# A change to a kernel

A Trainium2 kernel in Tile. Each change is traced through the code before it is run; then its result is given, and at the end why.

## The inputs

From the reference program:

~~~python
D_MODEL = 1024
BATCH = 1
SEQ = 1024
DEPTH = 2
DEC_BATCH = 8
DEC_SEQ = 1
PAST_LEN = 8192
PAGE_SIZE = 128
N_MIXERS = 2
N_CONV_LAYERS = (DEPTH + 1) // 2
N_RWKV_LAYERS = DEPTH // 2
N_META = 16
CONV_WIDTH = 31
CONV_BUF = CONV_WIDTH - 1
HEAD_SIZE = 64
N_HEADS = D_MODEL // HEAD_SIZE
D_FF = 4 * D_MODEL
DECAY_LORA = 64
AAA_LORA = 64
GATE_LORA = 128
RMS_EPS = 1e-6
LN_EPS = 1e-5
GN_EPS = 64e-5
L2_EPS = 1e-12
kernel_name = "hybrid_conformer_conv_rwkv7_step"
_drawn_inputs = setup_inputs
def setup_inputs(seed: int = 0) -> dict:
    key = jax.random.key(seed)
    ks = iter(jax.random.split(key, 64))
    D = D_MODEL
    NC = N_CONV_LAYERS
    NR = N_RWKV_LAYERS
    def nrm(shape, scale):
        return jax.random.normal(next(ks), shape, jnp.float32) * scale
    def uni(shape, lo, hi):
        return jax.random.uniform(next(ks), shape, jnp.float32, lo, hi)
    return {
        "x_prompt": nrm((BATCH, SEQ, D), 1.0),
        "x_sample": nrm((DEC_BATCH, DEC_SEQ, D), 1.0),
        "state_conv": nrm((NC, DEC_BATCH, CONV_BUF, D), 0.5),
        "state_shift": nrm((NR, DEC_BATCH, D), 1.0),
        "state_wkv": nrm((NR, DEC_BATCH, N_HEADS, HEAD_SIZE, HEAD_SIZE), 0.3),
        "meta_tokens": nrm((N_META, D), 1.0),
        "norm_mix": 1.0 + nrm((DEPTH, D), 0.05),
        "norm_mlp": 1.0 + nrm((DEPTH, D), 0.05),
        "norm_final": 1.0 + nrm((D,), 0.05),
        "conv_w_pw1": nrm((NC, D, 2 * D), D ** -0.5),
        "conv_b_pw1": nrm((NC, 2 * D), 0.02),
        "conv_w_dw": nrm((NC, CONV_WIDTH, D), CONV_WIDTH ** -0.5),
        "conv_b_dw": nrm((NC, D), 0.02),
        "conv_ln_g": 1.0 + nrm((NC, D), 0.05),
        "conv_ln_b": nrm((NC, D), 0.02),
        "conv_w_pw2": nrm((NC, D, D), D ** -0.5),
        "conv_b_pw2": nrm((NC, D), 0.02),
        "rwkv_x_mix": uni((NR, 6, D), 0.0, 1.0),
        "rwkv_w_r": nrm((NR, D, D), D ** -0.5),
        "rwkv_w_k": nrm((NR, D, D), D ** -0.5),
        "rwkv_w_v": nrm((NR, D, D), D ** -0.5),
        "rwkv_w_o": nrm((NR, D, D), D ** -0.5),
        "rwkv_w0": uni((NR, D), -3.0, 1.0),
        "rwkv_w1": nrm((NR, D, DECAY_LORA), 0.5 * D ** -0.5),
        "rwkv_w2": nrm((NR, DECAY_LORA, D), 0.5 * DECAY_LORA ** -0.5),
        "rwkv_a0": nrm((NR, D), 0.1),
        "rwkv_a1": nrm((NR, D, AAA_LORA), 0.5 * D ** -0.5),
        "rwkv_a2": nrm((NR, AAA_LORA, D), 0.5 * AAA_LORA ** -0.5),
        "rwkv_g1": nrm((NR, D, GATE_LORA), D ** -0.5),
        "rwkv_g2": nrm((NR, GATE_LORA, D), GATE_LORA ** -0.5),
        "rwkv_k_k": 0.85 + nrm((NR, D), 0.05),
        "rwkv_k_a": 1.0 + nrm((NR, D), 0.05),
        "rwkv_r_k": nrm((NR, N_HEADS, HEAD_SIZE), 0.1),
        "rwkv_gn_g": 1.0 + nrm((NR, D), 0.05),
        "rwkv_gn_b": nrm((NR, D), 0.02),
        "w_mlp_in": nrm((DEPTH, D, D_FF), D ** -0.5),
        "w_mlp_out": nrm((DEPTH, D_FF, D), D_FF ** -0.5),
    }
def setup_inputs(seed=0):
    import zlib
    import numpy as np
    out = dict(_drawn_inputs(seed))
    spreads = {}
    factors = {'conv_b_pw1': 2.681, 'conv_ln_b': 3.063, 'rwkv_gn_g': 3.55, 'rwkv_gn_b': 8.0}
    for name, (base, spread) in spreads.items():
        noise = np.random.default_rng([zlib.crc32(name.encode()), seed]).standard_normal(out[name].shape)
        drawn = base * np.exp(spread * noise) if base else spread * noise
        out[name] = __import__('jax').numpy.asarray(drawn.astype(out[name].dtype))
    for name, factor in factors.items():
        out[name] = (out[name] * factor).astype(out[name].dtype)
    return out
~~~

## The kernel

This version passes the check below. Parts that the changes do not touch are left out, as marked.

~~~python
# ... lines 1 to 5 stand in the diff
from concourse.masks import make_identity
F32 = mybir.dt.float32
F32R = mybir.dt.float32r
BF16 = mybir.dt.bfloat16
AF = mybir.ActivationFunctionType
ALU = mybir.AluOpType
AX = mybir.AxisListType
PSUM = bass.MemoryType.PSUM
P = 128
D = 1024
KT = D // P
DFF = 4096
META = 16
SEQ = 1024
DEC = 8
NP_TOK = META + SEQ
T = NP_TOK + DEC
CW = 31
CB = CW - 1
# ... lines 25 to 32 left out
G2 = [(16, 328), (344, 352), (696, 352)]
# ... lines 34 to 39 left out
def hybrid_step(tc, x_prompt, x_sample, state_conv, state_shift, state_wkv, meta_tokens,
# ... lines 41 to 49 left out
    ctx = ExitStack()
    with ctx:
        def pool(stack, name, bufs, **kw):
            return stack.enter_context(tc.tile_pool(name=name, bufs=bufs, reuse_waits="tile", **kw))
# ... lines 54 to 58 left out
        eps_t = consts.tile([P, 4], F32, name="eps_t")
# ... lines 60 to 103 left out
        def vec(name, i):
            c = col[name] + i
            return pvec[:, c:c + 1]
        cur = {}
        def open_tmp(stack, nmax, tag, bufs=3, stats=True, **kw):
            cur["n"] = cur["wide"] = nmax
            cur["tmp"] = pool(stack, f"tmp{tag}", bufs, **kw)
            if stats:
                cur["stat"] = pool(stack, f"stat{tag}", 1, **kw)
        def stat(name, tag, bufs, w=None):
            return cur["stat"].tile([P, w or cur["n"]], F32, name=name, tag=tag, bufs=bufs)
        def open_weights(stack, raw_bufs, bufs, tag):
            if raw_bufs:
                cur["raw"] = pool(stack, f"wraw{tag}", raw_bufs)
            cur["wsp"] = pool(stack, f"wsp{tag}", 1)
            cur["bufs"] = bufs
        kept_place = tc.keep_in_program_order
        def split(hi, lo, src, eng_lo):
            nc.scalar.copy(hi, src)
            return eng_lo.tensor_sub(lo, src, hi.bitcast(F32))
        def load_raw(src, shape, name):
            a, b = shape
            raw = cur["raw"].tile([P, 8 * P], F32, name=f"{name}_raw", tag="raw")
            nc.sync.dma_start(raw[:, :a * b].rearrange("p (a b) -> p a b", a=a), src)
            return raw
        def load_w(src, shape, name, eng_lo, tag="w", raw=None, keep=False):
# ... lines 130 to 138 stand in the diff
            step = 2 * P if eng_lo is nc.gpsimd else a * b
            for c in range(0, a * b, step):
                cs = slice(c, min(c + step, a * b))
                eng_lo.tensor_sub(lo[:, cs], raw[:, cs], hi[:, cs].bitcast(F32))
            v = lambda t: t[:, :a * b].rearrange("p (a b) -> p a b", a=a)
            return v(hi), v(lo)
        def col_src(w, m):
            return w[:, m * P:(m + 1) * P].rearrange("(k p) c -> p k c", p=P)
        def load_col(w, m, name, eng_lo, tag="w", keep=False):
            return load_w(col_src(w, m), (KT, P), name, eng_lo, tag, keep=keep)
        def blocks_of(raw):
            return raw.rearrange("p (a b) -> p a b", a=KT)
        def col_stream(cols, ahead):
            raws = {}
            for i in range(len(cols)):
                for j in range(i, min(i + ahead + 1, len(cols))):
                    if j not in raws:
                        raws[j] = load_raw(col_src(*cols[j][:2]), (KT, P), cols[j][2])
                yield blocks_of(raws.pop(i))
        def mm3(ps, w, act, first, last, onto=False):
# ... lines 159 to 165 stand in the diff
            ps = bank(f"ps_{name}")
            for k in range(KT):
                mm3(ps[:, :n], block_of(w, k), [tile_of(part, k)[:, :n] for part in act], k == 0, k == KT - 1)
                if fill and k == KT // 2 - 1:
                    fill()
            return ps
        def block_of(w, k):
            hi, lo = w[k // UK] if isinstance(w, list) else w
# ... lines 174 to 189 stand in the diff
            return [[pl.tile([P, nmax], F32R, name=f"{name}_{q}{k}", tag=f"act{q}{k}") for k in range(KT)] for q in "hl"]
        def new_act(pl, name, nmax, tag="act"):
            return (pl.tile([P, KT, nmax], F32R, name=f"{name}_h", tag=f"{tag}h"),
                    pl.tile([P, KT, nmax], F32R, name=f"{name}_l", tag=f"{tag}l"))
        def tt(name, tag):
            return cur["tmp"].tile([P, cur["n"]], F32, name=name, tag=tag)
        def mean_parts(src, n, name, square, tag="acc"):
            accs = []
            for i, eng in enumerate((nc.gpsimd, nc.vector)):
                acc = stat(f"acc_{name}{i}", f"{tag}{i}", 1)
                ks = range(i, KT, 2)
                for j, k in enumerate(ks):
                    if square:
                        d = tt(f"sq_{name}{k}", "t1") if j else acc
                        nc.scalar.activation(d[:, :n], src[:, k, :n], AF.Square)
                        d = d[:, :n]
                    else:
                        d = src[:, k, :n]
                    if j:
                        eng.tensor_add(acc[:, :n], acc[:, :n] if square or j > 1 else src[:, ks[0], :n], d)
                accs.append(acc)
            return accs
        def mean_bcast(accs, n, name):
            ps = bank(f"st_{name}", "x")
# ... lines 214 to 220 stand in the diff
                nc.scalar.activation(sq, src, AF.Square)
                i = k % len(engs)
                if k >= KT - 2:
                    out.append(sq)
                elif k < len(engs):
                    (out if own else first).append(sq)
# ... lines 227 to 233 stand in the diff
        def rstd_of(ps, n, eps_i, name, tag="rs", bufs=2):
            sd = stat(f"sd_{name}", "sd", 1)
            nc.scalar.activation(sd[:, :n], ps[:, :n], AF.Sqrt, bias=eps_t[:, eps_i:eps_i + 1])
            rs = stat(f"rs_{name}", tag, bufs)
            nc.vector.reciprocal(rs[:, :n], sd[:, :n])
            return rs
        def mlp_in(pl, hv, n, layer, name, sums):
            late = []
            def rs():
                if not late:
                    late.append(rstd_of(mean_bcast(sums, n, name), n, 0, name, "rsm", 2))
                return late[0]
            ah, al = (new_acts if layer else new_act)(pl, name, cur["wide"])
            if not layer:
                rs()
            for k in range(KT):
                g = vec("norm_mlp", layer * KT + k)
                hi, lo = tile_of(ah, k), tile_of(al, k)
                nc.scalar.activation(hi[:, :n], hv[:, k, :], AF.Copy, scale=g)
                nc.vector.scalar_tensor_tensor(lo[:, :n], hv[:, k, :], g, hi[:, :n].bitcast(F32),
                                               op0=ALU.mult, op1=ALU.subtract)
            return ah, al, rs
        def ranked(offset, gen):
            it = iter(gen)
            while True:
                with tc.high_priority(offset=offset):
                    try:
                        wait = next(it)
# ... lines 262 to 264 left out
        def filler(points, *streams):
            its = [(chain.from_iterable(gens), n) for gens, n in streams]
            seen = [0.0] * len(its)
            calls = [0]
            def fill():
                calls[0] += 1
                for i, (it, n) in enumerate(its):
                    while seen[i] < n * calls[0] / points:
                        seen[i] += next(it, n + 1)
            return fill, chain.from_iterable(it for it, _ in its)
        marks = {}
        MLP_POINTS = 6 * DFF // P
# ... lines 277 to 280 left out
        def mlp(layer, groups, lag, eng_w, eng_h, fill=None, done=None):
            w_in, w_out = w_mlp_in[layer], w_mlp_out[layer]
            nj = DFF // P
            hid = {}
# ... lines 285 to 291 left out
            def inp(j, w, group):
                gn, hv, n, ah, al, rs, hid_pool = group
                if j % 2 == 0:
                    hid[gn, j // 2] = [hid_pool.tile([P, 2, cur["wide"]], F32R, name=f"h{q}{layer}{gn}_{j}", tag=f"h{q}") for q in "hl"]
                hh, hl = hid[gn, j // 2]
# ... lines 297 to 303 left out
            def out(b, i, w, group):
                gn, hv, n, ah, al, rs, hid_pool = group
                hh, hl = hid[gn, b]
# ... lines 307 to 336 left out
            wo = list(load_out(nj // 2 - 1))
# ... lines 338 to 344 left out
        with ExitStack() as l0:
# ... lines 346 to 349 left out
            actp = [pool(l0, f"actp0{i}", 1) for i in range(2)]
# ... lines 351 to 362 left out
            def segments(g):
                c0, n = G0[g]
                out = []
                for c in range(0, n, P):
# ... lines 367 to 371 left out
                    lo, hi = max(a, META), min(b, NP_TOK)
# ... lines 373 to 395 left out
                st = cur["raw"].tile([P, D], F32, name=f"stg{i}", tag="raw")[:, :P]
# ... lines 397 to 406 left out
                wst = cur["raw"].tile([P, D], F32, name="wst", tag="raw")[:CW, :]
# ... lines 408 to 446 left out
            def pw1(g, act, fill, ready=()):
                n, npr = G0[g][1], prompt_of(g)
                ws = chain(ready, chain.from_iterable(pw1_weights(g, m) for m in range(len(ready) // 2, KT)))
# ... lines 450 to 464 left out
            def conv(g):
                n, ug = prompt_of(g), u[g]
                for pair in range(0, KT, 2):
                    ms = (pair, pair + 1)
                    acc = {m: psc.tile([P, 512], F32, name=f"cv{g}_{m}", tag="cv") for m in ms}
# ... lines 470 to 487 left out
            def conv_dec(c, c_col):
                sd = [decp.tile([P, D], F32, name=f"sdec{i}", tag="st", bufs=2)[:4 * CB, :] for i in range(2)]
# ... lines 490 to 525 left out
            MW = 6
# ... lines 527 to 529 left out
            def ln_silu(g):
# ... lines 531 to 550 left out
                rs = rstd_of(ps, n, 1, f"ln{g}")
# ... lines 552 to 568 left out
            def norm_out(g):
                c0, n = G0[g]
                hv = h[g][:, :, :n]
# ... lines 572 to 579 left out
                rs = mean_bcast(parts, n, f"d{g}")
                sd = stat(f"sd_d{g}", "sd", 1)
# ... lines 582 to 590 left out
            def post(g):
# ... lines 592 to 595 left out
                add, sums = square_sums(n, f"m0{g}", lambda k: u[g][:, k, :n], (nc.gpsimd, nc.vector), True)
                pw2(g, ln_act[g], add)
                hv = h[g][:, :, :n]
                ah, al, rs = mlp_in(actp[1], hv, n, 0, f"m0{g}", sums)
# ... lines 600 to 609 left out
                fill, rest = filler(MLP_POINTS, *streams)
# ... lines 611 to 614 left out
            with ExitStack() as s:
                TX = 32
                EARLY = 1
                xin = pool(s, "xin", 3)
                fill, rest = filler(8 * KT, ([ranked(CV0, conv(0)), ranked(CV0, ln_silu(0))], EARLY * (15 * KT // 2 + 2 + 2 * MW + KT)))
# ... lines 620 to 623 left out
                first = pw1_weights(0, 0)
# ... lines 625 to 651 left out
                own, prev = (xin.tile([P, D], F32, name=f"lr{s_}", tag="xt").rearrange("p (k c) -> p k c", k=KT) for s_ in "op")
# ... lines 653 to 676 left out
        def block_ind(w, name, view):
            nb = P // w
# ... lines 679 to 743 left out
        def second(parts, name):
            raw = lorap.tile([P, D], F32, name=name)
# ... lines 746 to 751 left out
        sst = cur["raw"].tile([P, D], F32, name="sst", tag="raw")
# ... lines 753 to 760 left out
            so = cur["raw"].tile([P, D], F32, name="so", tag="raw")
# ... lines 762 to 811 left out
        def proj(w, act, n, name, fill=None, at=(2, 5)):
# ... lines 813 to 818 left out
        sums = []
# ... lines 820 to 826 left out
                def add():
                    for j in range(4):
                        nc.tensor.matmul(pn[32 * j:32 * j + 32, :n // 4], head_sel(p), sq[:, n // 4 * j:n // 4 * (j + 1)],
                                         start=p == 0, stop=p == KT - 1, tile_position=(0, 32 * j))
# ... lines 831 to 856 left out
        def mixer_in(g, tick):
# ... lines 858 to 872 left out
            def narrow_w(name, srcs):
                out = []
                for q, src in enumerate(srcs):
                    raw = wide.tile([P, 4 * P], F32, name=nm(name, q) + "_raw", tag="wide")
# ... lines 877 to 923 left out
            def first():
# ... lines 925 to 1100 left out
                o = aside if aside is not None else wk.tile([P, 256], F32, name=f"tt{c}_{j}", tag="tt")[:B]
# ... lines 1102 to 1160 left out
        landed = set()
# ... lines 1162 to 1168 left out
        def chunk(c):
# ... lines 1170 to 1206 left out
            sw = w_([P, KT, HS], "sw", c)
# ... lines 1208 to 1240 left out
            fs = w_([P, KT, HS], "fs", c, "w1")
# ... lines 1242 to 1271 left out
        def invert():
            while invs:
                wait = next(invs[0], None)
# ... lines 1275 to 1326 left out
        def norm_gate():
# ... lines 1328 to 1362 left out
            for c in range(1, NCH, 2):
# ... lines 1364 to 1367 left out
                lo = META + (c - 1) * HS
                for hf in range(2):
                    rest = load_rest(hf, lo, P)
# ... lines 1371 to 1387 left out
            rest = load_rest(0, NP_TOK, DEC)
# ... lines 1389 to 1391 left out
            for hf in range(2):
                if hf:
                    rest = load_rest(hf, NP_TOK, DEC)
# ... lines 1395 to 1401 left out
        def norms_to(c):
            while st["normed"] < c:
                wait = next(ng, None)
# ... lines 1405 to 1407 left out
        def settle(c):
            while st["normed"] < c:
                advance(CHUNK_WAIT * NCH, c)
                next(ng)
        PACE = [0, 1.4, 1.3, 2.4]
        def tick(g, slow):
            invert()
            advance(PACE[g] * slow, NCH - 1)
            next(ng, None)
        in_order = lambda: tc.manual_schedule(engines={nc.tensor.engine})
        with in_order():
            shift_in()
            for _ in prepare(0):
                pass
            carry["keys"] = keys(0, lambda: None)
            for _ in range(KT + 1):
                next(carry["keys"])
            for g in range(4):
                mixer_in(g, lambda slow=1.0: tick(g, slow))
            for _ in range(4):
                tick(3, 1.0)
            carry["tail"]()
            invert()
            settle(-(-(sum(G2[0]) - META) // HS))
# ... lines 1432 to 1477 stand in the diff
                accs = mean_parts(hv, n, f"f{g}", True)
                yield 3
                for k in range(KT):
                    if k % 2:
                        nc.scalar.activation(hv[:, k, :], hv[:, k, :], AF.Copy, scale=vec("norm_final", k))
                    else:
                        nc.vector.tensor_scalar(hv[:, k, :], hv[:, k, :], vec("norm_final", k), None, op0=ALU.mult)
                    if k == 3:
                        yield 2
                starts = range(0, n, P)
                ps = bank(f"fs{g}", "x")
                for j, i in enumerate(starts):
                    w = min(P, n - i)
                    for q, acc in enumerate(accs):
                        nc.tensor.matmul(ps[:w, j:j + 1], acc[:, i:i + w], ones_d[:, 0:1], start=q == 0, stop=q == 1)
                ss = stat(f"os{g}", "os", 1, 4)
                whole = n // P
                for w, js in ((P, slice(0, whole)), (n % P, slice(whole, len(starts)))):
                    if js.stop > js.start:
                        nc.scalar.activation(ss[:w, js], ps[:w, js], AF.Sqrt, bias=eps_t[:w, 0:1])
                        nc.vector.reciprocal(ss[:w, js], ss[:w, js])
                yield 2
                for j, i in enumerate(starts):
                    w = min(P, n - i)
                    c = lo - META + i
                    np_ = max(0, min(w, SEQ - c))
                    ot = cur["raw"].tile([P, D], F32, name=f"ot{g}_{i}", tag="raw")
                    for hf in range(2):
                        pt = bank(f"pf{g}{i}{hf}", two if hf else "w" if two == "w" else "mm")
                        for q in range(4):
                            nc.tensor.transpose(pt[:w, q * P:(q + 1) * P], hv[:, hf * 4 + q, i:i + w], ident)
                        cs = slice(hf * 512, (hf + 1) * 512)
                        if hf:
                            nc.scalar.activation(ot[:w, cs], pt[:w, :], AF.Copy, scale=ss[:w, j:j + 1])
                        else:
                            nc.vector.tensor_scalar(ot[:w, cs], pt[:w, :], ss[:w, j:j + 1], None, op0=ALU.mult)
                    if np_:
                        nc.sync.dma_start(o_y_prompt[0, c:c + np_, :], ot[:np_, :])
                    if np_ < w:
                        nc.sync.dma_start(o_y_sample.rearrange("b t d -> (b t) d"), ot[np_:w, :])
                    yield 5
            def until(last):
                while st["done"] < last:
                    with tc.high_priority(offset=RE):
# ... lines 1522 to 1531 stand in the diff
                return (g, hv, n, *mlp_in(actp, hv, n, 1, f"m1{g}", sums), hidp)
            DL, DN, NL = 74, 96, 16
            wide, right = max(n for lo, n in G2[1:]), dict(side="right")
            def next_h():
                lw.close()
                residp2 = pool(l1, "resid2", 2, **right)
# ... lines 1538 to 1540 left out
            def late_start(n):
                for _ in range(n):
                    yield 1
            fill, rest = filler(2 * KT + MLP_POINTS,
                                ([until(NCH - 1), next_h()], FA * CHUNK_WAIT * (NCH - 1 - st["done"]) + INV),
                                ([late_start(DL), decode_step()], DL + DN), ([late_start(NL), norms_to(NCH)], NGA + NL))
            add, sums = sums_of(0)
            with in_order():
                load_h(0, residp, cur["wide"])
                mixer_out(0, actp, fill, add)
# ... lines 1551 to 1577 stand in the diff
                split(hi, lo, src, eng)
            def later_half(sums):
                norm1 = normed(1, sums)
                acts = new_acts(actp, "b2", wide)
                hi_lo["7"], hi_lo["3"] = ([t[i * UK:(i + 1) * UK] for t in acts] for i in range(2))
                for k in range(UK):
                    yield 1
                    norm1(k)
                    norm1(UK + k)
                    t3 = tt(f"t3_{k}", "t1")[:, :n]
                    nc.vector.tensor_sub(t3, f32_of[1][UK + k], f32_of[1][k])
# ... lines 1589 to 1600 stand in the diff
            def first_half(sums):
                norm2 = normed(2, sums)
                acts = new_acts(actp2, "b1", wide)
                hi_lo["1"], hi_lo["2"] = ([t[i * UK:(i + 1) * UK] for t in acts] for i in range(2))
                six = residp.tile([P, KT, wide], F32R, name="t2", tag="h")
                hi_lo["6"] = [[six[:, i * UK + k, :] for k in range(UK)] for i in range(2)]
                spare = [("ey", 3), ("eq", 1), ("ebv", 1), ("egt", 2)]
                five = [wn.tile([P, KT * HS], F32R, name=f"t1_{tag}{i}", tag=tag, bufs=b)[:, :n] for tag, b in spare for i in range(b)]
                five += [combp.tile([P, wide], F32R, name="t1_7")]
                four = [combp.tile([P, wide], F32R, name=f"t4_{i}") for i in range(KT)]
                hi_lo["5"], hi_lo["4"] = ([t[:UK], t[UK:]] for t in (five, four))
                a, b = f32_of[1], f32_of[2]
                for i in range(2):
                    for k in range(UK):
                        norm2(i * UK + k)
                        parted("12"[i], k, b[i * UK + k], nc.vector)
                for k in range(UK):
                    nc.vector.tensor_sub(a[k], a[k], b[k])
                    nc.vector.tensor_sub(a[UK + k], a[UK + k], a[k])
                    parted("6", k, a[UK + k], nc.vector)
                for k in range(UK):
                    nc.vector.tensor_sub(b[UK + k], b[UK + k], a[UK + k])
                    parted("4", k, b[UK + k], nc.gpsimd)
                for k in range(UK):
# ... lines 1625 to 1637 stand in the diff
                    nc.vector.tensor_sub(s2, s1, a11)
                    nc.vector.tensor_sub(s4, a12, s2)
                    sums_w[s] = {"1": a11, "2": a12, "3": s4, "4": a22, "5": s1, "6": s2, "7": a21}
                return unit(sums_w[s][q], f"wi1_{s}_{q}")
            def evict(s, i, g, c):
                if (g, s) not in hid:
                    hid[g, s] = [HID[g].tile([P, 2, wide], F32R, name=f"h{q}1{g}_{s}", tag=f"h{q}") for q in "hl"]
# ... lines 1645 to 1688 stand in the diff
                    raws[s, u // 2] = load_raw(src, (2, 4 * P), f"wo1_{s}_{u // 2}").rearrange("p (a b) -> p a b", a=2)
                return unit(raws[s, u // 2][:, :, u % 2 * 2 * P:(u % 2 + 1) * 2 * P], f"wo1_{s}_{u}")
            def out(s, m, g, w):
                hh, hl_ = hid[g, s]
                ps = bank(f"out1_{s}_{g}_{m}")
                for j in range(2):
                    c = slice(m % 2 * P, (m % 2 + 1) * P)
                    mm3(ps[:, :n], [part[:, j, c] for part in w], (hh[:, j, :n], hl_[:, j, :n]), j == 0, j == 1)
                nc.vector.tensor_add(hl[g][:, m, :n], hl[g][:, m, :n], ps[:, :n])
            def outs(s):
                for u in range(KT // 2):
                    w = out_weight(s, u)
                    for g in G:
                        for m in (2 * u, 2 * u + 1):
                            out(s, m, g, w)
                            yield
            def take(it, count):
                for _ in range(count):
                    next(it, None)
# ... lines 1708 to 1730 stand in the diff
                s = NS - 1
                ws = []
                for q, o in zip(LAST, END):
                    if q == "3":
                        take(pend, 2 * KT)
# ... lines 1736 to 1742 stand in the diff
                fill, rest = filler(KT, ([final(G[0], "mm")], 24))
                for m in range(KT):
                    out(s, m, G[1], ws[m // 2])
                    fill()
            for it in (rest, final(G[1], "V")):
                for _ in it:
                    pass
_INS = ['x_prompt', 'x_sample', 'state_conv', 'state_shift', 'state_wkv', 'meta_tokens',
        'norm_mix', 'norm_mlp', 'norm_final', 'conv_w_pw1', 'conv_b_pw1', 'conv_w_dw', 'conv_b_dw',
        'conv_ln_g', 'conv_ln_b', 'conv_w_pw2', 'conv_b_pw2', 'rwkv_x_mix', 'rwkv_w_r', 'rwkv_w_k',
        'rwkv_w_v', 'rwkv_w_o', 'rwkv_w0', 'rwkv_w1', 'rwkv_w2', 'rwkv_a0', 'rwkv_a1', 'rwkv_a2',
# ... lines 1754 to 1758 left out
def kernel(**inputs):
    import numpy as _np
    import concourse.bacc as _bacc
    from concourse.bass_utils import run_bass_kernel_spmd as _run
    nc = _bacc.Bacc("TRN2", target_bir_lowering=False, num_devices=1)
    arrays, args = {}, []
    for name in _INS:
        a = _np.ascontiguousarray(inputs[name])
        arrays[f"in_{name}_dram"] = a
        args.append(nc.dram_tensor(f"in_{name}_dram", a.shape, mybir.dt.from_np(a.dtype), kind="ExternalInput").ap())
    for i, (shape, dtype) in enumerate(_OUTS):
        dt = mybir.dt.from_np(_np.dtype(dtype))
        args.append(nc.dram_tensor(f"out_{i}_dram", shape, dt, kind="ExternalOutput").ap())
# ... lines 1772 to 1775 left out
~~~

## The check

Each version is built for the chip and then run in the instruction-level simulator with its race detector on. The run must end, and the outputs must be finite and agree with the reference within bounds. A version can fail by a data race, a semaphore race, a deadlock, NaN or inf, wrong values, a read of memory that it has not written, or a refusal by the build. The simulator fills memory that was never written with NaN and refuses most reads of bytes that still belong to an earlier tile. Tile gives a tile its slot at its first write; tiles of one tag take their slots in the order in which the code first writes them, while other ready work may be reordered; a deadlock over slots is found when the kernel is built.

## Change 1, to the kernel above

~~~diff
--- before.py
+++ after.py
@@ -1,5 +1,5 @@
 from contextlib import ExitStack, nullcontext
-from itertools import chain
+from itertools import chain, cycle
 import concourse.bass as bass
 import concourse.tile as tile
 from concourse import mybir
@@ -130,9 +130,12 @@
             a, b = shape
             if raw is None:
                 raw = load_raw(src, shape, name)
-            nb = cur["bufs"][tag]
-            hi = cur["wsp"].tile([P, 8 * P], F32R, name=f"{name}_hi", tag=tag + "h", bufs=nb)
-            lo = cur["wsp"].tile([P, 8 * P], F32R, name=f"{name}_lo", tag=tag + "l", bufs=nb)
+            if "slot" in cur:
+                hi, lo = cur["slot"](name)
+            else:
+                nb = cur["bufs"][tag]
+                hi = cur["wsp"].tile([P, 8 * P], F32R, name=f"{name}_hi", tag=tag + "h", bufs=nb)
+                lo = cur["wsp"].tile([P, 8 * P], F32R, name=f"{name}_lo", tag=tag + "l", bufs=nb)
             cast = nc.scalar.copy(hi[:, :a * b], raw[:, :a * b])
             if keep:
                 kept_place(cast)
@@ -159,7 +162,7 @@
             nc.tensor.matmul(ps, w[0], act[0], start=first, stop=False, skip_group_check=onto)
             nc.tensor.matmul(ps, w[1], act[0], start=False, stop=False, skip_group_check=onto)
             nc.tensor.matmul(ps, w[0], act[1], start=False, stop=last, skip_group_check=onto)
-        UK, UB = KT // 2, 8
+        UK = KT // 2
         def bank(name, tag="mm"):
             return cur[tag].tile([P, 512], F32, name=name, tag=tag)
         def dense(w, act, n, name, fill=None):
@@ -174,16 +177,18 @@
             k = k % UK if isinstance(w, list) else k
             return hi[:, k, :], lo[:, k, :]
         def unit(src, name, keep=False):
-            hi, lo = (cur["units"].tile([P, UK, P], F32R, name=f"{name}_{q}", tag="u" + q, bufs=UB) for q in "hl")
+            if not cur.get("pair"):
+                cur["pair"] = [t[:, i * UK * P:(i + 1) * UK * P] for t in cur["slot"](name) for i in range(2)]
+            hi, lo = cur["pair"].pop(0), cur["pair"].pop(len(cur["pair"]) // 2)
             a, b = src.shape[1:]
-            hv, lv = (t.rearrange("p k c -> p (k c)").rearrange("p (a b) -> p a b", a=a) for t in (hi, lo))
+            hv, lv = (t.rearrange("p (a b) -> p a b", a=a) for t in (hi, lo))
             cast = nc.scalar.copy(hv, src)
             if keep:
                 kept_place(cast)
             step = 2 * P // b
             for i in range(0, a, step):
                 nc.gpsimd.tensor_sub(lv[:, i:i + step], src[:, i:i + step], hv[:, i:i + step].bitcast(F32))
-            return (hi, lo) if b == P else (hv, lv)
+            return hv, lv
         def tile_of(act, k):
             return act[k] if isinstance(act, list) else act[:, k]
         def new_acts(pl, name, nmax):
@@ -214,7 +219,7 @@
             for i, acc in enumerate(accs):
                 nc.tensor.matmul(ps[:, :n], ones_d, acc[:, :n], start=i == 0, stop=i == len(accs) - 1)
             return ps
-        def square_sums(n, name, place, engs, own=False):
+        def square_sums(n, name, place, engs, own=False, tag=None):
             out, first = [], []
             def add(k, src):
                 sq = place(k)
@@ -227,7 +232,7 @@
                 else:
                     a = b = out[i][:, :n] if i < len(out) else None
                     if a is None:
-                        out.append(stat(f"acc_{name}{i}", f"acc{i}", 1))
+                        out.append(stat(f"acc_{name}{i}", *(tag or (f"acc{i}", 1))))
                         a, b = out[i][:, :n], first[i]
                     engs[i].tensor_add(a, b, sq)
             return add, out
@@ -1432,46 +1437,55 @@
         ld.close()
         with ExitStack() as l1:
             open_tmp(l1, N2, "2", 3, False)
+            rings = [pool(l1, f"wsp{i}", 1) for i in "fs"]
             actp = pool(l1, "actp1", 1)
             cur["stat"] = pool(l1, "stat2", 1)
             residp = pool(l1, "resid1", 1)
             hidp = pool(l1, "hidp1", 2)
-            lf = ctx.enter_context(ExitStack())
-            open_weights(lf, 0, {"w": 5}, "f")
+            cur["ring"], cur["turn"] = (0, 0, 0, 0, 1), 0
+            def slot(name):
+                i = cur["ring"][cur["turn"] % len(cur["ring"])]
+                cur["turn"] += 1
+                return [rings[i].tile([P, 8 * P], F32R, name=f"{name}_{q}", tag="w" + q, bufs=(4, 1)[i]) for q in ("hi", "lo")]
+            cur["slot"] = slot
             hl = {}
             NGA, FA, FB, INV = 180, 1.5, 40, 24
             def load_h(g, residp, wide):
                 lo, n = G2[g]
                 hl[g] = residp.tile([P, KT, wide], F32, name=f"h1_{g}", tag="h")
                 nc.sync.dma_start(hl[g][:, :, :n], d_h[:, :, lo:lo + n])
-            def mixer_out(g, actp, fill, add):
+            def load_z(g, actp, after=lambda: None):
                 lo, n = G2[g]
-                h1 = hl[g]
-                def block(m):
-                    if not g:
-                        return load_col(rwkv_w_o[0], m, f"wo{g}_{m}", nc.gpsimd, keep=m > 0)
-                    raw = blocks_of(load_raw(col_src(rwkv_w_o[0], m), (KT, P), f"wo{g}_{m}"))
-                    return [unit(raw[:, i * UK:(i + 1) * UK], f"wo{g}_{m}_{i}", m > 0) for i in range(2)]
                 z = new_acts(actp, f"z{g}", cur["wide"])
-                ws, per = [], 8 * P // n
+                per = 8 * P // n
                 for p in range(0, KT, per):
                     t = cur["raw"].tile([P, 8 * P], F32, name=f"zr{g}{p}", tag="raw")
                     some = min(per, KT - p)
                     v = t[:, :some * n].rearrange("p (k t) -> p k t", k=some)
                     nc.sync.dma_start(v, d_z[:, p:p + some, lo:lo + n])
                     if p == 0:
-                        ws.append(block(0))
+                        after()
                     for i in range(some):
                         low = split(z[0][p + i][:, :n], z[1][p + i][:, :n], v[:, i], nc.vector)
                 scans.setdefault(4, low.ins)
-                ws.append(block(1))
+                return z
+            def wo_block(m, name):
+                return load_col(rwkv_w_o[0], m, f"wo{name}_{m}", nc.gpsimd, keep=m > 0)
+            def wo_product(g, m, w, z, fill, add):
+                n = G2[g][1]
+                h1 = hl[g]
+                ps = dense(w, z, n, f"oo{g}_{m}", fill)
+                nc.vector.tensor_add(h1[:, m, :n], h1[:, m, :n], ps[:, :n])
+                add(m, h1[:, m, :n])
+                fill()
+            def mixer_out(g, actp, fill, add):
+                ws = []
+                z = load_z(g, actp, lambda: ws.append(wo_block(0, g)))
+                ws.append(wo_block(1, g))
                 for m in range(KT):
                     if m + 2 < KT:
-                        ws.append(block(m + 2))
-                    ps = dense(ws.pop(0), z, n, f"oo{g}_{m}", fill)
-                    nc.vector.tensor_add(h1[:, m, :n], h1[:, m, :n], ps[:, :n])
-                    add(m, h1[:, m, :n])
-                    fill()
+                        ws.append(wo_block(m + 2, g))
+                    wo_product(g, m, ws.pop(0), z, fill, add)
             def final(g, two="w"):
                 lo, n = G2[g]
                 hv = hl[g][:, :, :n]
@@ -1522,10 +1536,10 @@
                         invert()
                         wait = next(rec)
                     yield (next(ng, None) or 1) if wait is None else wait
-            def sums_of(g):
+            def sums_of(g, tag=None):
                 n = G2[g][1]
                 return square_sums(n, f"m1{g}", lambda k: cur["tmp"].tile([P, cur["n"]], F32, name=f"sq{g}_{k}", tag="t2")[:, :n],
-                                   (nc.gpsimd, nc.vector))
+                                   (nc.gpsimd, nc.vector), tag=tag)
             def group(g, actp, hidp, sums):
                 n = G2[g][1]
                 hv = hl[g][:, :, :n]
@@ -1551,27 +1565,21 @@
                 mlp(1, [group(0, actp, hidp, sums)], 2, nc.gpsimd, nc.vector, fill)
                 for _ in rest:
                     pass
-            lf.close()
             cur["wide"] = wide
-            cur["units"] = pool(l1, "units", UB)
-            mixed_w = pool(l1, "mixw", 5)
             actp2, hidp2 = pool(l1, "actp2", 1, **right), pool(l1, "hidp2", 2, **right)
-            fill, rest = filler(2 * KT, ([final(0)], FB))
-            add, sums = sums_of(1)
-            with in_order():
-                mixer_out(1, actp, fill, add)
-            with in_order():
-                for _ in rest:
-                    pass
             combp = pool(l1, "combp", 1)
+            cur["ring"] = (0,)
             G, HID = (2, 1), {1: hidp, 2: hidp2}
             n = wide
             f32_of, hi_lo = {}, {}
             def normed(g, sums):
-                rs = rstd_of(mean_bcast(sums, n, f"m1{g}"), n, 0, f"m1{g}", "rsm", 2)
+                ps = mean_bcast(sums, n, f"m1{g}")
+                rs = stat(f"sd_m1{g}", "sd", 1)
+                nc.scalar.activation(rs[:, :n], ps[:, :n], AF.Sqrt, bias=eps_t[:, 0:1])
+                nc.vector.reciprocal(ps[:, :n], rs[:, :n])
                 tiles = [HID[g].tile([P, 2, wide], F32, name=f"nf{g}_{i}", tag="h" + "hl"[i % 2]) for i in range(KT // 2)]
                 f32_of[g] = [tiles[k // 2][:, k % 2, :n] for k in range(KT)]
-                return lambda k: nc.vector.scalar_tensor_tensor(f32_of[g][k], hl[g][:, k, :n], vec("norm_mlp", KT + k), rs[:, :n],
+                return lambda k: nc.vector.scalar_tensor_tensor(f32_of[g][k], hl[g][:, k, :n], vec("norm_mlp", KT + k), ps[:, :n],
                                                                 op0=ALU.mult, op1=ALU.mult)
             def parted(q, k, src, eng):
                 hi, lo = (t[k] for t in hi_lo[q])
@@ -1589,12 +1597,33 @@
                     parted("7", k, t3, nc.vector)
                     yield 1
                     parted("3", k, f32_of[1][UK + k], nc.vector)
-            fill, rest = filler(2 * KT, ([late_start(2), later_half(sums)], 2 + 2 * UK + 2))
-            add, sums = sums_of(2)
+            LEAD = 3
+            adds = {}
+            fill, rest = filler(3 * KT, ([late_start(4), final(0)], FB + 4))
+            fills = {1: fill, 2: fill}
             with in_order():
-                mixer_out(2, actp2, fill, add)
+                for g in (1, 2):
+                    adds[g] = sums_of(g, ("rsm", 2) if g == 2 else None)
+                ws = {}
+                zs = {1: load_z(1, actp, lambda: ws.update({0: wo_block(0, "")}))}
+                for m in (1, 2):
+                    ws[m] = wo_block(m, "")
+                for m in range(KT + LEAD):
+                    if m < KT:
+                        if m + 3 < KT:
+                            ws[m + 3] = wo_block(m + 3, "")
+                        wo_product(1, m, ws[m], zs[1], fills[1], adds[1][0])
+                    if m == 0:
+                        zs[2] = load_z(2, actp2)
+                    if m == KT - 1:
+                        for _ in rest:
+                            pass
+                        fills[2], rest = filler(2 * LEAD + 2, ([late_start(1), later_half(adds[1][1])], 2 * UK + 1))
+                    if m >= LEAD:
+                        wo_product(2, m - LEAD, ws.pop(m - LEAD), zs[2], fills[2], adds[2][0])
                 for _ in rest:
                     pass
+            sums = adds[2][1]
             lps.close()
             for tag, bufs in (("mm", 3), ("x", 1), ("V", 2), ("Z", 1), ("X", 1)):
                 cur[tag] = pool(l1, f"pair{tag}", bufs, space=PSUM)
@@ -1625,13 +1654,17 @@
                     parted("5", k, a[k], nc.gpsimd)
             w_in, w_out = w_mlp_in[1], w_mlp_out[1]
             NS = DFF // (2 * P)
-            raws, sums_w, hid, held = {}, {}, {}, {}
+            raws, sums_w, hid, held, ahead = {}, {}, {}, {}, {}
+            spare = [rings[1].tile([P, 8 * P], F32, name=f"sw{q}", tag="w" + q) for q in ("hi", "lo")]
+            spare = [t[:, i * UK * P:(i + 1) * UK * P] for t in spare for i in range(2)]
+            spare.append(combp.tile([P, UK * P], F32, name="sw"))
+            mixed = cycle([t.rearrange("p (k c) -> p k c", k=UK) for t in spare])
             def weight(s, q):
                 if s not in raws:
                     raws[s] = [blocks_of(load_raw(col_src(w_in, 2 * s + i), (KT, P), f"wi1_{2 * s + i}")) for i in range(2)]
                     (a11, a12), (a21, a22) = ((r[:, :UK], r[:, UK:]) for r in raws[s])
                     order = (4, 1, 2) if s == 0 else (1, 2, 4)
-                    made = {i: mixed_w.tile([P, UK, P], F32, name=f"s{i}_{s}", tag="s") for i in order}
+                    made = {i: next(mixed) for i in order}
                     s1, s2, s4 = (made[i] for i in (1, 2, 4))
                     nc.vector.tensor_add(s1, a21, a22)
                     nc.vector.tensor_sub(a21, a11, a21)
@@ -1645,44 +1678,48 @@
                 hh, hl_ = hid[g, s]
                 split(hh[:, i, :n], hl_[:, i, :n], c, nc.vector)
             def squared(c):
-                nc.vector.scalar_tensor_tensor(c, c, 0.0, c, op0=ALU.max, op1=ALU.mult)
-            def snap(name, ps, tag=None, bufs=1):
-                t = (stat(name, tag, bufs) if tag else tt(name, "t2"))[:, :n]
+                nc.scalar.activation(c, c, AF.Relu)
+                nc.scalar.activation(c, c, AF.Square)
+            def snap(name, ps, tags=None):
+                t = (stat(name, *tags) if tags else tt(name, "t2"))[:, :n]
                 nc.scalar.copy(t, ps)
                 return t
-            def product(s, q, early=False):
-                w = weight(s, q)
-                tag = "Y" if early and q == "3" else {"2": "X", "7": "Z", "4": "Z"}.get(q, "V")
+            def landed(s, q, early):
+                ps = held[s, bank_of(q, early)]
+                if q in "17" or early and q == "3":
+                    tags = {"7": (f"acc{s}", 1), "3": ("rsm", 2)}.get(q) if early else None
+                    held[s, {"1": "m1", "7": "z1", "3": "y3"}[q]] = snap(f"s{q}_{s}", ps, tags)
+                    return
+                if q == "6":
+                    held[s, "u2"] = snap(f"s{q}_{s}", ps)
+                    return
+                g, i = {"2": (0, 0), "4": (0, 1), "5": (1, 1), "3": (1, 0)}[q]
+                if q == "3":
+                    squared(ps)
+                    evict(s, i, G[g], ps)
+                    return
+                c = tt(f"c{s}_{q}", "t1")[:, :n] if q == "5" else ps
+                nc.vector.tensor_add(c, ps, held.pop((s, {"2": "m1", "4": "u2", "5": "z1"}[q])))
+                squared(c)
+                evict(s, i, G[g], c)
+                if (s, "y3") in held and q == "5":
+                    nc.vector.tensor_add(ps, ps, held.pop((s, "y3")))
+                    squared(ps)
+                    evict(s, 0, G[1], ps)
+            def bank_of(q, early):
+                return "Y" if early and q == "3" else {"2": "X", "7": "Z", "4": "Z"}.get(q, "V")
+            def product(q, *sets, early=False):
+                ws = [ahead.pop((s, q), None) or weight(s, q) for s in sets]
+                tag = bank_of(q, early)
                 first = tag == "Y" or q in "127"
                 if first:
-                    held[s, tag] = bank(f"{tag}{s}", "mm" if tag == "Y" or early and s and tag == "Z" else tag)[:, :n]
-                ps = held[s, tag]
+                    for s in sets:
+                        held[s, tag] = bank(f"{tag}{s}", "mm" if tag == "Y" or early and s and tag != "V" else tag)[:, :n]
                 for k in range(UK):
-                    mm3(ps, block_of([w], k), [t[k][:, :n] for t in hi_lo[q]], first and k == 0, k == UK - 1, not first)
-                c = lambda: tt(f"c{s}_{q}", "t1")[:, :n]
-                if tag == "Y":
-                    held[s, "y3"] = snap(f"y3_{s}", ps, f"acc{s}")
-                elif q == "1":
-                    held[s, "m1"] = snap(f"m1_{s}", ps)
-                elif q == "7":
-                    held[s, "z1"] = snap(f"z1_{s}", ps, *(("sd", 1) if s else ("rsm", 2)) if early else ())
-                elif q == "6":
-                    held[s, "u2"] = snap(f"u2_{s}", ps)
-                if q in "245":
-                    t = c()
-                    nc.vector.tensor_add(t, ps, held.pop((s, {"2": "m1", "4": "u2", "5": "z1"}[q])))
-                    squared(t)
-                    evict(s, *{"2": (0, G[0]), "4": (1, G[0]), "5": (1, G[1])}[q], t)
-                if q == "3" and not early:
-                    t = c()
-                    nc.scalar.activation(t, ps, AF.Relu)
-                    nc.scalar.activation(t, t, AF.Square)
-                    evict(s, 0, G[1], t)
-                if q == "5" and (s, "y3") in held:
-                    t = held.pop((s, "y3"))
-                    nc.vector.tensor_add(t, ps, t)
-                    squared(t)
-                    evict(s, 0, G[1], t)
+                    for s, w in zip(sets, ws):
+                        mm3(held[s, tag], block_of([w], k), [t[k][:, :n] for t in hi_lo[q]], first and k == 0, k == UK - 1, not first)
+                for s in sets:
+                    landed(s, q, early)
             def out_weight(s, u):
                 if (s, u // 2) not in raws:
                     src = w_out[2 * s * P:(2 * s + 2) * P, u * 2 * P:(u + 2) * 2 * P].rearrange("(j p) c -> p j c", p=P)
@@ -1708,23 +1745,20 @@
             ORDER, LAST = "1762543", "1276453"
             MID, END = (0, 2, 3, 3, 3, 3, 2), (0, 0, 2, 4, 5, 5, 0)
             with in_order():
-                product(0, "7", True)
+                for s in range(2):
+                    ahead.update({(s, q): weight(s, q) for q in "73"})
+                product("7", 0, 1, early=True)
                 first_half(sums)
-                product(0, "3", True)
-                for q in "73":
-                    product(1, q, True)
-                for s in range(2):
-                    for q in "12":
-                        product(s, q, True)
-                for q in "645":
-                    for s in range(2):
-                        product(s, q)
+                for q in "3126":
+                    product(q, 0, 1, early=True)
+                for q in "45":
+                    product(q, 0, 1)
                 pend = outs(0)
                 take(pend, 2 * KT)
                 pend = outs(1)
                 for s in range(2, NS - 1):
                     for q, o in zip(ORDER, MID):
-                        product(s, q)
+                        product(q, s)
                         take(pend, o)
                     take(pend, 2 * KT)
                     pend = outs(s)
@@ -1736,7 +1770,7 @@
                         ws = [out_weight(s, u) for u in range(KT // 2)]
                         for m in range(5):
                             out(s, m, G[0], ws[m // 2])
-                    product(s, q)
+                    product(q, s)
                     take(pend, o)
                 for m in range(5, KT):
                     out(s, m, G[0], ws[m // 2])
~~~

### Trace

1. Hunks in diff order.
- The import gains `cycle`.
- `load_w` takes hi and lo from `cur["slot"]` when it is set.
- `unit` cuts one 8*P slot pair into halves.
- `square_sums` gains `tag`.
- The l1 pools become `rings` (4 and 1 buffers), replacing `lf`, `units` and `mixw`.
- `mixer_out` is split into `load_z`, `wo_block` and `wo_product`.
- `normed` keeps its factor in PSUM bank "x".
- Groups 1 and 2 share `rwkv_w_o` blocks, with `LEAD = 3`.
- The mixed sums cycle over five fixed buffers.
- `squared` moves to ScalarE and runs in place on PSUM.
- `product` takes several sets, and the early order changes.

2. `unit` halves. The list is [hi0, hi1, lo0, lo1]. `pop(0)` gives hi0; three remain, so `pop(1)` gives lo0. Next, `pop(0)` gives hi1; one remains, so `pop(0)` gives lo1. Then the list is empty and a new slot is drawn. `hv` is [P, 4, 128] for input weights and [P, 2, 256] for output weights, which match `hi[:, k, :]` and `part[:, j, c]`. The pairing is right.

3. Space. The old second phase held units at 8 x 2 x 2 KiB = 32 KiB and mixw at 10 KiB, so 42 KiB. Now the rings hold 5 x 2 x 4 KiB = 40 KiB and `sw` takes 2 KiB: 42 KiB again. In the group 0 phase both versions have 40 KiB. No growth.

4. Are the mixed buffers overwritten early? Set 0 has order (4, 1, 2): s4=T0, s1=T1, s2=T2. Set 1 has s1=T3, s2=T4, s4=T0. `ahead.update` makes (0,7) and (0,3) before (1,7), so the cast of s4 of set 0 reads T0 before set 1 writes it in code order, and Tile tracks the WAR. Set 2 takes T1, T2, T3 after `product("5", 0, 1)` has read T1 and T3. Set 3 takes T4, T0, T1 after set 2 ends. The ring-1 tiles are drawn after `cur["ring"] = (0,)`, so no weight competes for them.

5. Stat tags. Does final(0)'s `acc0` collide with group 1's? `filler(3 * KT, ... FB + 4)` gives 44/24 = 1.83 per call. Calls 1 and 2 spend the four late yields. Call 3, in the middle of product m=1, runs `mean_parts`. Call 4 scales. Call 5, mid m=2, issues the `fs` matmuls that read the accumulators. Group 1 first writes `acc0` in `add(2)`, after call 5. So final's tiles come first and free themselves. Group 2's accumulators use "rsm" with 2 buffers; group 0's rsm is finished with its mlp.

6. Tag t2, 3 buffers. Group 2 holds sq0 and sq1 from m=3 and 4; group 1's sq5 uses the third. Group 2's sq2 frees sq0, and sq3 at m=6 frees sq1 while group 1's sq6 is held. At m=7, sq7 makes two held. Then the new filler gives 9/8 per call: its first call, mid group-2 product 4, takes the late yield and starts `later_half`, whose `mean_bcast` reads sq6 and sq7. Group 2's sq4 fits in any case. Later, "1" snaps two tiles, freed by "2"; "6" snaps two, freed by "4".

7. Weight slots in the shared loop. Iteration m requests ws[m+3], while ws[m-3] is read by group 2 at its end: seven blocks named, four slots. ws[4], requested at m=1, needs ws[0], last read by group 2's product 0 at m=3. Product 1(4) comes after that on TensorE, so the slot is free in time. For the last, ws[7] needs ws[3], read at m=6, before product 1(7). The matmul order itself has no cycle.

8. But the cast of ws[4] has `keep=m > 0`, thus `kept_place(cast)`. Would it hold later ScalarE work? Between lie the final's squares (call 3), which the `fs` matmul at m=2 needs, and TensorE must pass that matmul before product 2(0). If keeping its place also held later ScalarE instructions behind the blocked cast, this would be a cycle. If it only stops the cast from moving ahead of earlier work, the cast waits and the squares go first. The body of `tc.keep_in_program_order` is not printed and the Trainium skill does not say; no verdict can rest on it, but it stays the main risk.

9. Raw slots. While ws[4], ws[5] and ws[6] wait, the final's first `ot` comes at call 7, mid m=3, as a fourth raw. The old early products already kept four raws live for sets 0 and 1. The next `ot` waits only for the first one's DMA. No cycle with four.

10. PSUM tags in the pair phase. Early "7": Z and one mm. "3": two mm, freed by snaps. "1": two V. "2": X and one mm, with Z1 still held: two of three mm. Slots come from a free pool, so X1 takes one that Y freed. V accumulates 1+6+5 and Z 7+4, as before.

11. Is the in-place squaring safe? "2" is the last use of X, "4" of Z, and late "3" of V. "5" writes t1 because late V is still needed; with `y3`, `c` is written before `ps` is altered. The next `first` matmul clears the has_written bits, and PSUM writes by ScalarE or VectorE leave the bits alone, as the Trainium skill's PSUM page says. Each vector op has one PSUM tensor input: `tensor_add(c, ps, held)`, and `ps` in `scalar_tensor_tensor` beside `hl`. All PSUM writes are fp32, and Tile serialises same-bank engines. Relu followed by Square equals max(c,0)*c.

12. `normed(1)` keeps its "x" bank until its last norm. The remaining generator is drained before `lps.close()`, and final(0)'s `fs` bank is already read. `acts` on `actp` is drawn after product 1(7), the last reader of z1.

13. Names. `def landed` rebinds the earlier `landed = set()`; chunks and norms were drained before by `for _ in rest`. Other left-out uses of `slot` cannot be seen.

14. Weighing. The riskiest new access is the write of ws[m+3] into a slot freed only by group 2's product m-1; the TensorE order in `if m >= LEAD` closes it, unless the kept cast blocks ScalarE. Everything else closes on printed lines. The forecast is a pass, with a deadlock at build as the alternative.

Verdict before the run: it passes the check (chance of passing: 66 in 100).

### Result

The version passed the check. It also gave the right result on a Trainium2 chip.

## Why change 1 passed

A near version deadlocked:

~~~text
DeadlockException: Deadlock detected!
Tile wo1_0_1_raw_25383 (needed by I-25384, InstDMACopy from kernel.py::127) is waiting for a slot of tag 'raw' of pool 'wrawd' (bufs=5); all of that tag's slots are held by wi1_0_raw_24890, wi1_1_raw_24892, wi1_2_raw_24903, wi1_3_raw_24905, wo1_0_0_raw_25309.
Tile swlo_24886 (needed by I-24907, InstTensorTensor from kernel.py::1668) is waiting for a slot of tag 'wlo' of pool 'wsps' (bufs=1); all of that tag's slots are held by swlo_24885.
Tile swhi_24883 (needed by I-24897, InstTensorTensor from kernel.py::1671) is waiting for a slot of tag 'whi' of pool 'wsps' (bufs=1); all of that tag's slots are held by swhi_24884.
[cut]
~~~

From that version to this one:

~~~diff
--- before.py
+++ after.py
@@ -1569,5 +1569,5 @@
             actp2, hidp2 = pool(l1, "actp2", 1, **right), pool(l1, "hidp2", 2, **right)
             combp = pool(l1, "combp", 1)
-            cur["turn"] = 0
+            cur["ring"] = (0,)
             G, HID = (2, 1), {1: hidp, 2: hidp2}
             n = wide
@@ -1655,6 +1655,7 @@
             w_in, w_out = w_mlp_in[1], w_mlp_out[1]
             NS = DFF // (2 * P)
-            raws, sums_w, hid, held = {}, {}, {}, {}
-            spare = [rings[1].tile([P, 8 * P], F32, name=f"sw{q}", tag="w" + q)[:, i * UK * P:(i + 1) * UK * P] for q in ("hi", "lo") for i in range(2)]
+            raws, sums_w, hid, held, ahead = {}, {}, {}, {}, {}
+            spare = [rings[1].tile([P, 8 * P], F32, name=f"sw{q}", tag="w" + q) for q in ("hi", "lo")]
+            spare = [t[:, i * UK * P:(i + 1) * UK * P] for t in spare for i in range(2)]
             spare.append(combp.tile([P, UK * P], F32, name="sw"))
             mixed = cycle([t.rearrange("p (k c) -> p k c", k=UK) for t in spare])
@@ -1709,5 +1710,5 @@
                 return "Y" if early and q == "3" else {"2": "X", "7": "Z", "4": "Z"}.get(q, "V")
             def product(q, *sets, early=False):
-                ws = [weight(s, q) for s in sets]
+                ws = [ahead.pop((s, q), None) or weight(s, q) for s in sets]
                 tag = bank_of(q, early)
                 first = tag == "Y" or q in "127"
@@ -1745,4 +1746,6 @@
             MID, END = (0, 2, 3, 3, 3, 3, 2), (0, 0, 2, 4, 5, 5, 0)
             with in_order():
+                for s in range(2):
+                    ahead.update({(s, q): weight(s, q) for q in "73"})
                 product("7", 0, 1, early=True)
                 first_half(sums)
~~~

The five mixed-sum buffers were the easiest place to break. `mixed = cycle(...)` reuses them to the end, so all must be live together. Here `spare = [rings[1].tile(...) for q in ("hi", "lo")]` draws one tile per tag, and the next line slices each into halves. Two tiles fit the two one-buffer tags.

The near version called `rings[1].tile` inside the loop over `i`: two tiles per tag, each with one slot. `order = (4, 1, 2)` gives s4 the first tile, yet s1 and s2 are written first. That fits the message: `swhi_24883` waits on `swhi_24884`, and `swlo_24886` on `swlo_24885`. The holders return in later sets, so they are not released; the full raw slots are likely a consequence. The deciding rule, a slot per tile held through its last use, comes from the stated slot rule and the message.

Two more lines guard this. `cur["ring"] = (0,)` keeps weights out of ring 1, where `cur["turn"] = 0` left the old rotation. `ahead.update` casts set 0's "3" before set 1's s4 overwrites the same buffer. Without it set 0's "3" would be cast from set 1's s4, which gives wrong values; that version was not run.

The trace in hindsight. The forecast was right. Step 4 decided it: its buffer table for sets 0 to 3 recounts correctly, and it closed both the early overwrite and the competition from weights. It took the four halves as given and did not test that two tiles, not four, are drawn from tags with one slot; that was the near version's deadlock.

Step 8 rested on the body of `tc.keep_in_program_order`, which is not printed, step 13 on left-out lines, and step 9 on a raw count not printed; the message gives five. The result settles the step 8 doubt for this build: the kept cast of ws[4] made no cycle. It also settles step 9's slots and the use of `landed` and `slot` elsewhere for this run.

To carry over. When long-lived scratch is carved from a one-buffer tag, count the `tile()` calls inside the comprehension, not the slices. When such buffers are cycled, check that each value's last read is issued before its buffer is rewritten.
